# A change to a kernel

A Trainium2 kernel in Tile. Each change is traced through the code before it is run; then its result is given, and at the end why.

## The inputs

From the reference program:

~~~python
D_MODEL = 1024
BATCH = 1
SEQ = 1024
DEPTH = 1
RWKV_HEADS = 8
RWKV_HD = 64
RWKV_W = RWKV_HEADS * RWKV_HD
DECAY_LORA = 64
ICLR_LORA = 64
VRES_LORA = 32
GATE_LORA = 128
LNX_EPS = 64e-5
SB_HEADS = 8
SB_HD = 64
SB_W = SB_HEADS * SB_HD
SB_BLOCK = 128
MEM_LEN = 256
MEM_HEADS = 4
MEM_HD = 128
MEM_W = MEM_HEADS * MEM_HD
N_BRANCH = 3
BRANCH_W = 512
D_FF = 2816
CONV_W = 3
NORM_EPS = 1e-6
RWKV_SPLITS = (RWKV_W, RWKV_W, RWKV_W, DECAY_LORA, ICLR_LORA, GATE_LORA)
RWKV_COLS = sum(RWKV_SPLITS)
IN_COLS = RWKV_COLS + 3 * SB_W + MEM_W + N_BRANCH * D_MODEL
kernel_name = "hybrid_rwkv7_stickbreak_memxattn_convffn"
~~~

The reference program's inputs, by name, type and shape:

~~~text
x: float32 [1, 1024, 1024]
mem: float32 [1, 256, 1024]
norm1_g: float32 [1, 1024]
w_in: float32 [1, 1024, 6912]
shift_mu: float32 [1, 1792]
decay_w0: float32 [1, 512]
decay_w2: float32 [1, 64, 512]
iclr_a0: float32 [1, 512]
iclr_a2: float32 [1, 64, 512]
gate_g2: float32 [1, 128, 512]
k_k: float32 [1, 512]
k_a: float32 [1, 512]
r_k: float32 [1, 8, 64]
lnx_g: float32 [1, 512]
lnx_b: float32 [1, 512]
vres_v0: float32 [0, 512]
vres_v1: float32 [0, 512, 32]
vres_v2: float32 [0, 32, 512]
sb_q_norm_g: float32 [1, 64]
sb_k_norm_g: float32 [1, 64]
mem_norm_g: float32 [1, 1024]
w_mem_kv: float32 [1, 1024, 1024]
mem_q_norm_g: float32 [1, 128]
mem_k_norm_g: float32 [1, 128]
w_branch: float32 [1, 3, 512, 1024]
w_out: float32 [1, 1024, 1024]
norm2_g: float32 [1, 1024]
w_up: float32 [1, 1024, 5632]
conv_w: float32 [1, 3, 5632]
conv_b: float32 [1, 5632]
w_down: float32 [1, 2816, 1024]
~~~

## The kernel

This version passes the check below. Parts that the changes do not touch are left out, as marked.

~~~python
import itertools
import math
from contextlib import ExitStack
import numpy as np
import concourse.bass as bass
import concourse.tile as tile
from concourse import mybir
from concourse._compat import with_exitstack
F32 = mybir.dt.float32
F32R = mybir.dt.float32r
BF16 = mybir.dt.bfloat16
AF = mybir.ActivationFunctionType
ALU = mybir.AluOpType
AX = mybir.AxisListType
T = 1024
D = 1024
C = 64
NC = T // C
NG = NC // 2
FF = 2816
NF = FF // 128
MEM = 256
SBD = 64
OFF = 19.4
EXPM = math.exp(-0.5)
PCOLS = {}
_n = 0
for _name, _w in (
    ("g1", 8), ("mu", 14), ("w0", 4), ("a0", 4), ("k_k", 4), ("k_a", 4), ("r_k", 4),
    ("lnx_g", 4), ("lnx_b", 4), ("sbq", 1), ("sbk", 1), ("memg", 8), ("memq", 1),
    ("memk", 1), ("g2", 8), ("cw0", 44), ("cw1", 44), ("cw2", 44), ("cb", 44),
):
    PCOLS[_name] = (_n, _w)
    _n += _w
NPAR = _n
KON = {}
_n = 0
for _name, _w in (("ident", 128), ("blk", 128), ("ones", 128), ("mm", 128), ("ind", 2), ("sb", 128)):
    KON[_name] = (_n, _w)
    _n += _w
NKON = _n
class Trunk:
    def __init__(self, ctx, tc, I, out, dbg=None):
        self.ctx, self.tc, self.nc, self.I, self.out = ctx, tc, tc.nc, I, out
        self.dbg = dbg or {}
        self.uid = 0
    def nm(self, s):
        self.uid += 1
        return f"{s}_{self.uid}"
    def t4(self, tag="w4", dt=F32, n=1024):
        return self.pool_w.tile([128, n], dt, name=self.nm(tag), tag=tag, bufs=self.bufs_w[tag])
    def ps(self, tag="g"):
        return self.pool_ps.tile([128, 512], F32, name=self.nm(tag), tag=tag, bufs=self.bufs_p[tag])
    def small(self, tag, shape, dt=F32, bufs=2):
        return self.pool_s.tile(shape, dt, name=self.nm(tag), tag=tag, bufs=bufs)
    def par(self, name, i=0, n=1):
        o, _ = PCOLS[name]
        return self.params[:, o + i : o + i + n]
    def split_w(self, src):
        nc = self.nc
        raw = self.pool_wt.tile([128, 1024], F32, name=self.nm("wr"), tag="wr", bufs=2)
        nc.sync.dma_start(raw, src)
        hi = self.pool_wt.tile([128, 1024], F32R, name=self.nm("wh"), tag="wh", bufs=2)
        lo = self.pool_wt.tile([128, 1024], F32R, name=self.nm("wl"), tag="wl", bufs=2)
        nc.scalar.activation(hi, raw, AF.Copy)
        nc.gpsimd.tensor_tensor(lo, raw, hi.bitcast(F32), ALU.subtract)
        return hi, lo
    def mm3(self, outs, w, x, first, last):
        for pi, (a, b) in enumerate(((0, 0), (0, 1), (1, 0))):
            for h, o in enumerate(outs):
                self.nc.tensor.matmul(o, w[a], x[b][h], start=(first and pi == 0), stop=(last and pi == 2))
    def proj(self, src):
        w = self.split_w(src)
        out = [self.ps("mm"), self.ps("mm")]
        for k in range(8):
            ks = slice(k * 128, (k + 1) * 128)
            self.mm3(out, [a[:, ks] for a in w], self.xin(k), k == 0, k == 7)
        return out
    def transpose(self, out, in_):
        n = in_.shape[0]
        self.nc.tensor.transpose(out, in_, self.ident[:n, :n])
    def setup(self):
        nc, tc = self.nc, self.tc
        E = self.ctx.enter_context
        self.pool_c = E(tc.tile_pool(name="const", bufs=1))
        self.bufs_p = {"mm": 4, "g": 4}
        self.pool_ps = E(tc.tile_pool(name="psum", bufs=4, space=bass.MemoryType.PSUM))
        self.pool_d = E(tc.tile_pool(name="dram", bufs=1, space=bass.MemoryType.DRAM))
        self.pool_wt = E(tc.tile_pool(name="weights", bufs=2))
        self.pool_s = E(tc.tile_pool(name="small", bufs=2))
        self.kon = self.pool_c.tile([128, NKON], F32, name="kon")
        nc.sync.dma_start(self.kon, self.I["kon"])
        self.params = self.pool_c.tile([128, NPAR], F32, name="params")
        nc.sync.dma_start(self.params, self.I["params"])
        def kon(n):
            o, w = KON[n]
            return self.kon[:, o : o + w]
        self.ident, self.blk, self.ones = kon("ident"), kon("blk"), kon("ones")
        self.mm_mask, self.ind = kon("mm"), kon("ind")
        self.identb = self.pool_c.tile([128, 128], BF16, name="identb")
        nc.vector.tensor_copy(self.identb, self.ident)
        self.sbmask = self.pool_c.tile([128, 128], BF16, name="sbmask")
        nc.vector.tensor_scalar(self.sbmask, kon("sb"), -1e30, None, ALU.mult)
        self.half = self.pool_c.tile([128, 64], F32, name="half")
        nc.vector.memset(self.half, -0.5)
        self.offs = self.pool_c.tile([128, 2], F32, name="offs")
        nc.vector.memset(self.offs[:, 0:1], OFF)
        nc.vector.memset(self.offs[:, 1:2], -OFF)
        self.omm = self.pool_c.tile([128, 14], F32, name="omm")
        nc.vector.tensor_scalar(self.omm, self.par("mu", 0, 14), -1.0, 1.0, ALU.mult, ALU.add)
        self.omka = self.pool_c.tile([128, 4], F32, name="omka")
        nc.vector.tensor_scalar(self.omka, self.par("k_a", 0, 4), -1.0, 1.0, ALU.mult, ALU.add)
        self.scr = self.pool_d.tile([4, NG, 128, 1024], F32, name="scr")
        self.mad = self.pool_d.tile([128, 64, 64], F32, name="mad")
        self.vd = self.pool_d.tile([4, NG, 128, 128], F32, name="vd")
        self.td = self.pool_d.tile([4, NG, 64, 256], F32, name="td")
        self.yd = self.pool_d.tile([3, 4, 128, 1024], F32, name="yd")
        self.mrd = self.pool_d.tile([8, 128, 1024], F32, name="mrd")
        self.gsd = self.pool_d.tile([3, 8, 128, 1024], F32, name="gsd")
        self.x2d = self.pool_d.tile([8, 128, 1024], F32, name="x2d")
        self.khd = self.pool_d.tile([128, 1024], F32, name="khd")
        self.vmd = self.pool_d.tile([128, 1024], F32, name="vmd")
        self.ggd = self.pool_d.tile([4, 2, 128, 1024], F32, name="ggd")
    def rsqrt(self, out, ss, n, scale, eps):
        nc = self.nc
        t = self.small("rs", [128, 16])
        nc.vector.tensor_scalar(t[:, :n], ss, scale, eps, ALU.mult, ALU.add)
        nc.gpsimd.tensor_tensor(out, t[:, :n], self.half[:, :n], ALU.pow)
    def load_x(self):
        nc = self.nc
        self.xhi, self.xlo, sqs = [], [], []
        for k in range(8):
            raw = self.t4("at")
            nc.sync.dma_start(raw[:, :1024], self.I["xT"][k * 128 : (k + 1) * 128, :])
            hi = self.pool_x.tile([128, 1024], F32R, name=f"xhi{k}")
            lo = self.pool_x.tile([128, 1024], F32R, name=f"xlo{k}")
            sq = self.t4("qk")
            nc.scalar.activation(hi, raw[:, :1024], AF.Copy, scale=self.par("g1", k))
            nc.vector.scalar_tensor_tensor(lo, raw[:, :1024], self.par("g1", k), hi.bitcast(F32), ALU.mult, ALU.subtract)
            nc.scalar.activation(sq[:, :1024], raw[:, :1024], AF.Square)
            self.xhi.append(hi)
            self.xlo.append(lo)
            sqs.append(sq)
        self.xin = lambda k: [[t[k][:, h * 512 : (h + 1) * 512] for h in range(2)] for t in (self.xhi, self.xlo)]
        pst = self.ps("g")
        for j in range(8):
            for k in range(8):
                nc.tensor.matmul(pst[:, j : j + 1], sqs[k][:, j * 128 : (j + 1) * 128], self.ones[:, 0:1], start=(k == 0), stop=(k == 7))
        self.rsc = self.pool_c.tile([128, 8], F32, name="rsc")
        self.rsqrt(self.rsc, pst[:, :8], 8, 1.0 / D, 1e-6)
        self.rbc = self.pool_x.tile([128, 1024], F32, name="rbc")
        ex = self.t4("at")
        for j in range(8):
            nc.scalar.activation(ex[:, j * 128 : (j + 1) * 128], self.ones, AF.Copy, scale=self.rsc[:, j : j + 1])
        for h in range(2):
            pt = self.ps("g")
            for j in range(4):
                self.transpose(pt[:, j * 128 : (j + 1) * 128], ex[:, (h * 4 + j) * 128 : (h * 4 + j + 1) * 128])
            nc.scalar.activation(self.rbc[:, h * 512 : (h + 1) * 512], pt, AF.Copy)
    def shifted(self, ti, tag="w4"):
        nc = self.nc
        pp = self.proj(self.I["w_in"][ti])
        pr = self.t4(n=1026)
        nc.vector.memset(pr[:, 0:1], 0.0)
        for h in range(2):
            nc.vector.tensor_tensor(pr[:, 1 + h * 512 : 1 + (h + 1) * 512], pp[h], self.rbc[:, h * 512 : (h + 1) * 512], ALU.mult)
        tmp = self.t4()
        nc.scalar.activation(tmp[:, :1024], pr[:, 0:1024], AF.Copy, scale=self.par("mu", ti))
        out = self.t4(tag, n=1024)
        nc.vector.scalar_tensor_tensor(out[:, :1024], pr[:, 1:1025], self.omm[:, ti : ti + 1], tmp[:, :1024], ALU.mult, ALU.add)
        return out
    def bcast_heads(self, f, tag="w4"):
        nc = self.nc
        ex = self.t4(tag)
# ... lines 175 to 179 left out
        for h in range(2):
            pt = self.ps("g")
            for j in range(4):
                self.transpose(pt[:, j * 128 : (j + 1) * 128], ex[:, (h * 4 + j) * 128 : (h * 4 + j + 1) * 128])
            out.append(pt)
        return out
    def head_ss(self, sq):
        nc = self.nc
        pst = self.ps("g")
        for j in range(8):
            nc.tensor.matmul(pst[:, 2 * j : 2 * j + 2], sq[:, j * 128 : (j + 1) * 128], self.ind, start=True, stop=True)
        return pst[:, :16]
    def c8(self, x):
        return x.rearrange("p (c s) -> p c s", c=8)
    def spill(self, p, h, o, src):
        self.nc.sync.dma_start(
            self.scr[p, h * 4 : h * 4 + 4, :, o : o + 256].rearrange("g q c -> q g c"),
            src[:, :1024].rearrange("q (g c) -> q g c", g=4),
        )
    def rwkv_lora(self):
        nc = self.nc
        self.lora = self.t4("A", n=1024)
        nc.sync.dma_start(self.lora, self.I["lora"])
        self.seg = self.t4("A", n=1024)
        nc.sync.dma_start(self.seg, self.I["seg"])
        self.wa = self.shifted(12, tag="A")
        nc.scalar.activation(self.wa[0:64, :1024], self.wa[0:64, :1024], AF.Tanh)
        self.sg = self.shifted(13, tag="A")
        nc.scalar.activation(self.sg[:, :1024], self.sg[:, :1024], AF.Sigmoid)
    def rwkv_proj(self, p, out):
        for i in range(3):
            out.append(self.shifted((4, 0, 8)[i] + p, tag="at"))
            yield
    def rwkv_prep(self, p, krv):
        nc = self.nc
        k, r, v = krv
        lora, wa = self.lora, self.wa
        cs = slice(p * 128, (p + 1) * 128)
        halves = [slice(0, 512), slice(512, 1024)]
        a, g = self.t4("qk"), self.t4("qk")
        for hs in halves:
            pa = self.ps("g")
            nc.tensor.matmul(pa, lora[64:128, cs], wa[64:128, hs], start=True, stop=True)
            nc.scalar.activation(a[:, hs], pa, AF.Sigmoid, bias=self.par("a0", p))
        for hs in halves:
            pgh = self.ps("g")
            nc.tensor.matmul(pgh, lora[:, 512 + p * 128 : 512 + (p + 1) * 128], self.sg[:, hs], start=True, stop=True)
            nc.scalar.activation(g[:, hs], pgh, AF.Copy)
        kp = self.t4("qk")
        nc.scalar.activation(kp, a, AF.Identity, scale=self.par("k_a", p), bias=self.omka[:, p : p + 1])
        nc.vector.tensor_tensor(kp, k, kp, ALU.mult)
        yield
        su, P = self.t4("qk"), self.t4("qk", n=1025)
        for hs in halves:
            pu = self.ps("g")
            nc.tensor.matmul(pu, lora[0:64, cs], wa[0:64, hs], start=True, stop=True)
            nc.scalar.activation(su[:, hs], pu, AF.Sigmoid, bias=self.par("w0", p))
        nc.scalar.activation(P[:, :1024], k, AF.Square, scale=self.par("k_k", p))
        pst = self.head_ss(P)
        mx = self.small("rs", [128, 16])
        nc.vector.tensor_scalar(mx, pst, 1e-24, None, ALU.max)
        inv = self.small("inv", [128, 16])
        nc.gpsimd.tensor_tensor(inv, mx, self.half[:, :16], ALU.pow)
        yield
        rk = self.t4("qk")
        nc.vector.scalar_tensor_tensor(rk, r, self.par("r_k", p), kp, ALU.mult, ALU.mult)
        vt = self.t4("qk")
        for h, hs in enumerate(halves):
            pt = self.ps("g")
# ... lines 249 to 253 left out
        for hs in halves:
            pb = self.ps("g")
            nc.tensor.matmul(pb, self.blk, rk[:, hs], start=True, stop=True)
            nc.vector.tensor_tensor(bon[:, hs], pb, v[:, hs], ALU.mult)
        nc.vector.scalar_tensor_tensor(bon, bon, self.par("lnx_b", p), g, ALU.add, ALU.mult)
        nc.sync.dma_start(self.ggd[p, 1], bon)
        nc.scalar.activation(g, g, AF.Copy, scale=self.par("lnx_g", p))
        nc.sync.dma_start(self.ggd[p, 0], g)
        yield
        cc = Q = su
        nc.vector.tensor_tensor_scan(cc, self.seg, su, 0.0, ALU.mult, ALU.add)
        nc.scalar.activation(P[:, 1:1025], cc, AF.Exp, scale=-EXPM, bias=self.offs[:, 0:1])
        pc = self.pc[p]
        nc.scalar.activation(pc, cc.rearrange("p (c s) -> p c s", c=NC)[:, :, 63], AF.Exp, scale=-EXPM)
        nc.scalar.activation(Q, cc, AF.Exp, scale=EXPM, bias=self.offs[:, 1:2])
# ... lines 269 to 316 left out
    def inverse(self):
        nc = self.nc
        X = self.inst
        for s in range(1, 63):
            n = 63 - s
            tmp = self.pool_a.tile([128, 1024], F32, name=self.nm("it"), tag="it")
            tv = tmp[:, : s * n].rearrange("p (j t) -> p j t", j=s)
            nc.vector.tensor_tensor(tv, X[:, 0:s, s : s + 1].to_broadcast([128, s, n]), X[:, s : s + 1, s + 1 : 64].to_broadcast([128, s, n]), ALU.mult)
            nc.vector.tensor_tensor(X[:, 0:s, s + 1 : 64], X[:, 0:s, s + 1 : 64], tv, ALU.add)
        nc.vector.memset(X.rearrange("p s t -> p (s t)")[:, 0 : 64 * 64 : 65], 1.0)
        for p in range(4):
            for h2 in range(2):
                for cc in range(2):
                    i0 = p * 32 + h2 * 16 + cc
                    nc.sync.dma_start(self.td[p, :, :, cc * 128 + h2 * 64 : cc * 128 + h2 * 64 + 64], X[i0 : i0 + 15 : 2])
    def stage2(self):
        nc = self.nc
        self.y = [self.t4("qk") for _ in range(4)]
        ut = self.pool_a.tile([128, 8, 128], F32, name="ut", tag="it")
        U = [[ut[:, 2 * p + i] for i in range(2)] for p in range(4)]
# ... lines 337 to 339 left out
        for g in range(NG):
            Ls, VTs = [], []
            for p in range(4):
                L = self.t4("at")
                nc.sync.dma_start(L[:, :1024], self.scr[p, g])
                VT = self.t4("qk", n=512)
# ... lines 346 to 349 left out
            for cc in range(2):
                for p in range(4):
                    c = 2 * g + cc
                    L, VT = Ls[p], VTs[p]
# ... lines 354 to 356 left out
                    M = L[:, 512 + cc * 256 : 512 + (cc + 1) * 256]
# ... lines 358 to 413 left out
    def sb_v(self):
        nc = self.nc
        self.v = [self.t4("A", n=1024) for _ in range(4)]
        for jg in range(2):
            out = [self.ps("mm"), self.ps("mm"), self.ps("mm"), self.ps("mm")]
            for kt in range(4):
                hi, lo = self.split_w(self.I["w_v"][kt])
                for kk in range(2):
                    k = kt * 2 + kk
                    w = slice(kk * 512, (kk + 1) * 512)
                    for j in range(4):
                        js = slice((jg * 4 + j) * 128, (jg * 4 + j + 1) * 128)
                        for pi, (a, b) in enumerate(((self.xhi, hi), (self.xlo, hi), (self.xhi, lo))):
                            nc.tensor.matmul(out[j], a[k][:, js], b[:, w], start=(k == 0 and pi == 0), stop=(k == 7 and pi == 2))
            for j in range(4):
                jj = jg * 4 + j
                nc.scalar.activation(self.v[jj // 2][:, (jj % 2) * 512 : (jj % 2 + 1) * 512], out[j], AF.Copy, scale=self.rsc[:, jj : jj + 1])
            yield
    def head_norm(self, pst, nh, width, fold):
# ... lines 433 to 441 left out
        return f
    def sb_qk(self, p, out):
        nc = self.nc
        pp = self.proj(self.I["w_in"][18 + p])
        sq, kr = self.t4(), self.t4()
        for h in range(2):
            hs = slice(h * 512, (h + 1) * 512)
            nc.scalar.activation(sq[:, hs], pp[h], AF.Square)
            nc.scalar.activation(kr[:, hs], pp[h], AF.Copy, scale=self.par("sbk"))
        fk = self.head_norm(self.head_ss(sq), 2, SBD, 1.0)
        yield
        bc = self.bcast_heads(fk)
        khi, klo = self.t4("qk", F32R, 1024), self.t4("qk", F32R, 1024)
        for h in range(2):
            hs = slice(h * 512, (h + 1) * 512)
            nc.vector.tensor_tensor(kr[:, hs], kr[:, hs], bc[h], ALU.mult)
            nc.scalar.activation(khi[:, hs], kr[:, hs], AF.Copy)
            nc.vector.tensor_tensor(klo[:, hs], kr[:, hs], khi[:, hs].bitcast(F32), ALU.subtract)
        pp = self.proj(self.I["w_in"][14 + p])
        sq = self.t4()
        qhi, qlo = self.t4("qk", F32R, 1024), self.t4("qk", F32R, 1024)
        for h in range(2):
            hs = slice(h * 512, (h + 1) * 512)
            nc.scalar.activation(sq[:, hs], pp[h], AF.Square)
            nc.scalar.activation(qhi[:, hs], pp[h], AF.Copy, scale=self.par("sbq"))
            nc.vector.scalar_tensor_tensor(qlo[:, hs], pp[h], self.par("sbq"), qhi[:, hs].bitcast(F32), ALU.mult, ALU.subtract)
        f = self.head_norm(self.head_ss(sq), 2, SBD, SBD ** -0.5)
        nf = self.small("nf", [128, 16])
        nc.vector.tensor_scalar(nf, f, -1.0, None, ALU.mult)
        out.extend((qhi, qlo, khi, klo, f, nf))
        yield
    def sb_attn(self, p, qk):
        nc = self.nc
        qhi, qlo, khi, klo, f, nf = qk
        units = [(half, h2, half * 4 + bb) for half in range(2) for h2 in range(2) for bb in range(4)]
        st = {}
        def front(u):
            half, h2, b = units[u]
            q = slice(h2 * 64, h2 * 64 + 64)
            W = (b + 1) * 128
            ts = slice(b * 128, (b + 1) * 128)
            sn, sp = self.t4("at", n=1024), self.t4("at", n=1024)
            for w0 in range(0, W, 512):
                w1 = min(w0 + 512, W)
                pz = self.ps("g")
                last = w1 == W
                for pi, (x, z) in enumerate(((qhi, khi), (qhi, klo), (qlo, khi))):
                    nc.tensor.matmul(pz[:, : w1 - w0], x[q, ts], z[q, w0:w1], start=(pi == 0), stop=(pi == 2 and not last))
                if last:
                    nc.tensor.matmul(pz[:, w1 - w0 - 128 : w1 - w0], self.identb, self.sbmask, start=False, stop=True)
                i = 2 * b + h2
                nc.scalar.activation(sn[:, w0:w1], pz[:, : w1 - w0], AF.Sigmoid, scale=nf[:, i : i + 1])
                nc.scalar.activation(sp[:, w0:w1], pz[:, : w1 - w0], AF.Sigmoid, scale=f[:, i : i + 1])
            nc.vector.tensor_tensor_scan(sn[:, :W][:, ::-1], sn[:, :W][:, ::-1], sp[:, :W], 1.0, ALU.mult, ALU.bypass)
            nc.vector.tensor_tensor(sp[:, : W - 1], sp[:, : W - 1], sn[:, 1:W], ALU.mult)
            st[u] = (sn, sp)
        def back(u):
            half, h2, b = units[u]
            q = slice(h2 * 64, h2 * 64 + 64)
            W = (b + 1) * 128
            at, sp = st.pop(u)
            if h2 == 0 and b % 4 == 0:
                st["py"] = self.ps("mm")
            py = st["py"]
            for w0 in range(0, W, 512):
                w1 = min(w0 + 512, W)
                pt = self.ps("g")
                for o in range(w0, w1, 128):
                    self.transpose(pt[:, o - w0 : o - w0 + 128], sp[:, o : o + 128])
                nc.scalar.activation(at[:, w0:w1], pt[:, : w1 - w0], AF.Copy)
            for j in range(b + 1):
                vo = (j % 2) * 512 + p * 128 + h2 * 64
                nc.tensor.matmul(
                    py[q, (b % 4) * 128 : (b % 4 + 1) * 128], self.v[j // 2][:, vo : vo + 64], at[:, j * 128 : (j + 1) * 128],
                    start=(j == 0), stop=(j == b))
            if h2 == 1 and b % 4 == 3:
                hs = slice(half * 512, (half + 1) * 512)
                y = self.t4("ys", n=512)
                nc.scalar.activation(y, py, AF.Copy)
                nc.sync.dma_start(self.yd[1, p, :, hs], y)
                if "ys" in self.dbg:
                    nc.sync.dma_start(self.dbg["ys"][p * 128 : (p + 1) * 128, hs], y)
        SK = 2
        for u in range(len(units) + SK):
            if u < len(units):
                front(u)
            if u >= SK:
                back(u - SK)
            yield
    def mem_kv(self):
        nc = self.nc
        mhi, mlo, sqs = [], [], []
# ... lines 534 to 555 left out
        def mx(t, k, cs):
            o = (k % 4) * 256
            return t[k // 4][:, o + cs.start : o + cs.stop]
        vm = self.t4()
        pv = [self.ps("mm"), self.ps("mm")]
# ... lines 561 to 573 left out
        sq, kr = self.t4(), self.t4()
# ... lines 575 to 577 left out
            pk = self.ps("mm")[:, :256]
# ... lines 579 to 606 left out
    def mem_load(self):
        nc = self.nc
        kr, self.vm = self.t4("A"), self.t4("A")
        self.kx = [self.t4("A", F32R), self.t4("A", F32R)]
        nc.sync.dma_start(kr, self.khd)
        nc.sync.dma_start(self.vm, self.vmd)
        nc.scalar.activation(self.kx[0], kr, AF.Copy)
        nc.vector.tensor_tensor(self.kx[1], kr, self.kx[0].bitcast(F32), ALU.subtract)
    def mem_q(self, h, out):
        nc = self.nc
        pp = self.proj(self.I["w_in"][26 + h])
        sq = self.t4()
        qhi, qlo = self.t4("qk", F32R), self.t4("qk", F32R)
        for i in range(2):
            hs = slice(i * 512, (i + 1) * 512)
            nc.scalar.activation(sq[:, hs], pp[i], AF.Square)
            nc.scalar.activation(qhi[:, hs], pp[i], AF.Copy, scale=self.par("memq"))
            nc.vector.scalar_tensor_tensor(qlo[:, hs], pp[i], self.par("memq"), qhi[:, hs].bitcast(F32), ALU.mult, ALU.subtract)
        pst = self.ps("g")
        for j in range(8):
            nc.tensor.matmul(pst[:, j : j + 1], sq[:, j * 128 : (j + 1) * 128], self.ones[:, 0:1], start=True, stop=True)
        f = self.head_norm(pst, 1, 128, 128 ** -0.5)
        out.extend((qhi, qlo, f))
        yield
# ... lines 631 to 667 left out
            py = self.ps("mm")
# ... lines 669 to 677 left out
    def split_y(self, ys):
        nc = self.nc
        hi = self.pool_a.tile([128, 4, 1024], F32R, name=self.nm("yhi"), tag="inst")
# ... lines 681 to 687 left out
    def load_y(self, b):
        ys = []
        for k in range(4):
            y = self.t4("w4")
            self.nc.sync.dma_start(y, self.yd[b, k])
            ys.append(y)
        return self.split_y(ys)
    def gate(self, b, d):
        nc = self.nc
        pp = self.proj(self.I["w_in"][30 + b * 8 + d])
        g = self.t4()
        for h in range(2):
            hs = slice(h * 512, (h + 1) * 512)
            nc.vector.tensor_tensor(g[:, hs], pp[h], self.rbc[:, hs], ALU.mult)
        nc.scalar.activation(g, g, AF.Sigmoid)
        return g
    def branch_mm(self, b, d, w, y):
        out = [self.ps("mm"), self.ps("mm")]
        for k in range(4):
            ks = slice(k * 256 + (d % 2) * 128, k * 256 + (d % 2) * 128 + 128)
            self.mm3(out, [a[:, ks] for a in w], [[y[k][i][:, h * 512 : (h + 1) * 512] for h in range(2)] for i in range(2)], k == 0, k == 3)
        return out
    def gate_store(self, b, ds):
        for d in ds:
            g = self.gate(b, d)
            self.nc.sync.dma_start(self.gsd[b, d], g)
            self.stored.add((b, d))
            yield
    def gate_get(self, b, d):
        if (b, d) not in self.stored:
            return self.gate(b, d)
        g = self.t4()
        self.nc.sync.dma_start(g, self.gsd[b, d])
        return g
    def branch(self, b, first):
        nc = self.nc
        y = self.load_y(b)
        for d in range(8):
            g = self.gate_get(b, d)
            if d % 2 == 0:
                w = self.split_w(self.I["w_br"][b, d // 2])
            pp = self.branch_mm(b, d, w, y)
            for h in range(2):
                hs = slice(h * 512, (h + 1) * 512)
                nc.vector.tensor_tensor(g[:, hs], pp[h], g[:, hs], ALU.mult)
            if not first:
                o = self.t4()
                nc.sync.dma_start(o, self.mrd[d])
                nc.gpsimd.tensor_tensor(g, g, o, ALU.add)
            nc.sync.dma_start(self.mrd[d], g)
            yield
    def branch_last(self):
        nc = self.nc
        y = self.split_y(self.yT)
        self.mg = [[[self.pool_l.tile([128, 2, 512], F32R, name=f"mg{i}_{h}_{k}", tag="l4") for k in range(4)] for h in range(2)] for i in range(2)]
        for d in range(8):
# ... lines 744 to 747 left out
            nc.sync.dma_start(o, self.mrd[d])
            pp = self.branch_mm(0, d, w, y)
            for h in range(2):
                hs = slice(h * 512, (h + 1) * 512)
                nc.vector.tensor_tensor(g[:, hs], pp[h], g[:, hs], ALU.mult)
                nc.vector.tensor_tensor(g[:, hs], g[:, hs], o[:, hs], ALU.add)
                hi = self.mg[0][h][d // 2][:, d % 2]
                nc.scalar.activation(hi, g[:, hs], AF.Copy)
                nc.vector.tensor_tensor(self.mg[1][h][d // 2][:, d % 2], g[:, hs], hi.bitcast(F32), ALU.subtract)
    def r4(self, tag="r4", dt=F32, n=1024):
        return self.pool_r.tile([128, n], dt, name=self.nm(tag), tag=tag, bufs=self.bufs_r[tag])
    def out_proj(self):
        nc = self.nc
        wo = []
        for k in range(8):
            raw = self.pool_wt.tile([128, 1024], F32, name=self.nm("wr"), tag="wr", bufs=2)
            nc.sync.dma_start(raw, self.I["w_out"][k])
            hi, lo = self.r4(dt=F32R), self.r4(dt=F32R)
            nc.scalar.activation(hi, raw, AF.Copy)
            nc.gpsimd.tensor_tensor(lo, raw, hi.bitcast(F32), ALU.subtract)
            wo.append((hi, lo))
        self.h2 = [[], []]
        for half in range(2):
            for i in range(2):
                self.h2[i].append([
                    (self.pool_l if half else self.pool_h).tile([128, 2, 512], F32R, name=f"h2_{i}_{half}_{k}", tag="l4") for k in range(4)])
            for tq in range(4):
                tt = half * 4 + tq
                tl = slice(tq * 128, (tq + 1) * 128)
                pp = [self.ps("mm"), self.ps("mm")]
                for k in range(8):
                    self.mm3(pp, [self.mg[i][half][k // 2][:, k % 2, tl] for i in range(2)],
                             [[wo[k][i][:, n * 512 : (n + 1) * 512] for n in range(2)] for i in range(2)], k == 0, k == 7)
                x = self.r4("x2")
                nc.sync.dma_start(x, self.I["x"][tt * 128 : (tt + 1) * 128, :])
                for n in range(2):
                    ns = slice(n * 512, (n + 1) * 512)
                    nc.vector.tensor_tensor(x[:, ns], pp[n], x[:, ns], ALU.add)
                nc.sync.dma_start(self.x2d[tt], x)
                if "x2" in self.dbg:
                    nc.sync.dma_start(self.dbg["x2"][tt * 128 : (tt + 1) * 128, :], x)
                sq = self.r4("x2")
                ss = self.small("ss2", [128, 1])
                nc.scalar.activation(sq, x, AF.Square, accum_out=ss)
                rs = self.small("rs2", [128, 1])
                self.rsqrt(rs, ss, 1, 1.0 / D, 1e-6)
                nc.scalar.activation(sq, x, AF.Copy, scale=rs)
                for kb in range(2):
                    pt = self.ps("g")
                    for kk in range(4):
                        k = kb * 4 + kk
                        self.transpose(pt[:, kk * 128 : (kk + 1) * 128], sq[:, k * 128 : (k + 1) * 128])
                    for kk in range(4):
                        k = kb * 4 + kk
                        src = pt[:, kk * 128 : (kk + 1) * 128]
                        hi = self.h2[0][half][k // 2][:, k % 2, tl]
                        nc.scalar.activation(hi, src, AF.Copy, scale=self.par("g2", k))
                        nc.vector.scalar_tensor_tensor(self.h2[1][half][k // 2][:, k % 2, tl], src, self.par("g2", k), hi.bitcast(F32), ALU.mult, ALU.subtract)
        self.xin = lambda k: [[self.h2[i][h][k // 2][:, k % 2] for h in range(2)] for i in range(2)]
    def conv(self, ti):
        nc = self.nc
        pp = self.proj(self.I["w_up"][ti])
        u, c = self.r4("u", n=1026), self.r4("cv")
        nc.vector.memset(u[:, 0:2], 0.0)
        for h in range(2):
            hs = slice(h * 512, (h + 1) * 512)
            nc.scalar.activation(u[:, 2 + h * 512 : 2 + (h + 1) * 512], pp[h], AF.Copy)
            nc.scalar.activation(c[:, hs], pp[h], AF.Identity, scale=self.par("cw2", ti), bias=self.par("cb", ti))
        nc.vector.scalar_tensor_tensor(c, u[:, 1:1025], self.par("cw1", ti), c, ALU.mult, ALU.add)
        nc.vector.scalar_tensor_tensor(c, u[:, 0:1024], self.par("cw0", ti), c, ALU.mult, ALU.add)
        return c
    def ffn(self):
        nc = self.nc
        acc = []
        for tt in range(8):
            a = self.pool_l.tile([128, 1024], F32, name=f"acc{tt}", tag="l4")
            nc.sync.dma_start(a, self.x2d[tt])
            acc.append(a)
        G = 2
        for g in range(NF // G):
            act, wd = [], []
            for i in range(G):
                f = g * G + i
                cg = self.conv(f)
                cv = self.conv(NF + f)
                sg = self.r4("cv")
                nc.scalar.activation(sg, cg, AF.Sigmoid)
                nc.vector.tensor_tensor(cg, cg, sg, ALU.mult)
                nc.vector.tensor_tensor(cg, cg, cv, ALU.mult)
                hi, lo = self.r4("act", F32R), self.r4("act", F32R)
                nc.scalar.activation(hi, cg, AF.Copy)
                nc.vector.tensor_tensor(lo, cg, hi.bitcast(F32), ALU.subtract)
                act.append((hi, lo))
            for i in range(G):
                f = g * G + i
                raw = self.pool_wt.tile([128, 1024], F32, name=self.nm("wr"), tag="wr", bufs=2)
                nc.sync.dma_start(raw, self.I["w_down"][f])
                hi, lo = self.r4("wd", F32R), self.r4("wd", F32R)
                nc.scalar.activation(hi, raw, AF.Copy)
                nc.gpsimd.tensor_tensor(lo, raw, hi.bitcast(F32), ALU.subtract)
                wd.append((hi, lo))
            for tt in range(8):
                tl = slice(tt * 128, (tt + 1) * 128)
                pp = [self.ps("g"), self.ps("g")]
                for i in range(G):
                    self.mm3(pp, [a[:, tl] for a in act[i]], [[w[:, n * 512 : (n + 1) * 512] for n in range(2)] for w in wd[i]], i == 0, i == G - 1)
                for n in range(2):
                    ns = slice(n * 512, (n + 1) * 512)
                    nc.vector.tensor_tensor(acc[tt][:, ns], pp[n], acc[tt][:, ns], ALU.add)
                if g == NF // G - 1:
                    nc.sync.dma_start(self.out[0, tl, :], acc[tt])
    def weave(self, main, filler, ratio, off=300):
        acc = 0.0
        it = iter(main)
        while True:
            with self.tc.high_priority(offset=off):
                if next(it, self) is self:
                    return
            acc += ratio
            while acc >= 1.0:
                acc -= 1.0
                next(filler, None)
    def run(self):
        nc, tc = self.nc, self.tc
        self.setup()
        sx, sw, sl, sr = ExitStack(), ExitStack(), ExitStack(), ExitStack()
        self.pool_x = sx.enter_context(tc.tile_pool(name="xp", bufs=1))
        self.pool_a = sw.enter_context(tc.tile_pool(name="ap", bufs=1, side="right"))
        self.bufs_w = {"w4": 3, "A": 4, "qk": 8, "at": 6, "ys": 1}
        self.pc = [self.pool_a.tile([128, NC], F32, name=f"pc{p}") for p in range(4)]
        self.inst = self.pool_a.tile([128, 64, 64], F32, name="inst", tag="inst")
        self.stored = set()
        self.rsc2 = self.pool_c.tile([128, 8], F32, name="rsc2")
        drain = lambda g: [None for _ in g]
        chain = itertools.chain
        self.pool_w = sw.enter_context(tc.tile_pool(name="w1", bufs=1, side="right"))
        self.load_x()
        nc.vector.tensor_tensor(self.rsc2, self.rsc, self.rsc, ALU.mult)
        self.rwkv_lora()
        krv, qk, mq = ([[] for _ in range(4)] for _ in range(3))
        drain(self.rwkv_proj(0, krv[0]))
        for p in range(4):
            f = self.rwkv_proj(p + 1, krv[p + 1]) if p < 3 else self.sb_v()
            self.weave(self.rwkv_prep(p, krv[p]), f, 0.3)
            drain(f)
        drain(self.sb_qk(0, qk[0]))
        for p in range(4):
            f = self.sb_qk(p + 1, qk[p + 1]) if p < 3 else chain(self.mem_kv(), self.mem_q(0, mq[0]))
            self.weave(self.sb_attn(p, qk[p]), f, 0.25 if p < 3 else 0.5)
            drain(f)
        self.inverse()
        self.mem_load()
        for h in range(4):
            f = self.mem_q(h + 1, mq[h + 1]) if h < 3 else self.gate_store(1, range(0, 2))
            self.weave(self.mem_attn(h, mq[h]), f, 0.5)
            drain(f)
        f = chain(self.branch(1, True), self.branch(2, False), self.gate_store(0, range(8)))
        for _ in range(2):
            next(f)
        self.weave(self.stage2(), f, 0.2)
        with tc.high_priority(offset=300):
            self.group_norm()
        drain(f)
        sx.close()
        self.pool_l = sl.enter_context(tc.tile_pool(name="l4", bufs=16))
        self.branch_last()
        sw.close()
        self.bufs_r = {"r4": 16, "x2": 2, "u": 2, "cv": 4, "act": 6, "wd": 6}
        self.pool_h = sr.enter_context(tc.tile_pool(name="h2", bufs=8, side="right"))
        with tc.tile_pool(name="r4", bufs=16, side="right") as self.pool_r:
            self.out_proj()
        with tc.tile_pool(name="ff", bufs=2, side="right") as self.pool_r:
# ... lines 920 to 922 left out
def layout(inputs):
    f = lambda a: np.ascontiguousarray(np.asarray(a))
    g = {k: np.asarray(v) for k, v in inputs.items()}
    col = lambda a, n: a.reshape(n, 128).T
    w_in = g["w_in"][0]
    cw = g["conv_w"][0]
    par = np.concatenate([
        col(g["norm1_g"][0], 8), col(g["shift_mu"][0], 14), col(g["decay_w0"][0], 4), col(g["iclr_a0"][0], 4),
        col(g["k_k"][0], 4), col(g["k_a"][0], 4), col(g["r_k"][0].reshape(-1), 4), col(g["lnx_g"][0], 4), col(g["lnx_b"][0], 4),
        np.tile(g["sb_q_norm_g"][0], 2)[:, None], np.tile(g["sb_k_norm_g"][0], 2)[:, None], col(g["mem_norm_g"][0], 8),
        g["mem_q_norm_g"][0][:, None], g["mem_k_norm_g"][0][:, None], col(g["norm2_g"][0], 8),
        col(cw[0], 44), col(cw[1], 44), col(cw[2], 44), col(g["conv_b"][0], 44)], axis=1)
    i = np.arange(128)
    kon = np.zeros((128, NKON), np.float32)
    def put(n, a):
        o, w = KON[n]
        kon[:, o : o + w] = a
    put("ident", np.eye(128))
    put("blk", (i[:, None] // 64 == i[None, :] // 64))
    put("ones", 1.0)
    s, t = (i % 64)[:, None], (i % 64)[None, :]
    mm = np.where(i[None, :] < 64, s <= t, s < t)
    put("mm", mm)
    put("ind", (i[:, None] // 64 == np.arange(2)[None, :]))
    tiles = lambda w, n: w.reshape(8, 128, n, 128).transpose(2, 1, 0, 3).reshape(n, 128, 1024)
    put("sb", (i[:, None] <= i[None, :]))
    rows = lambda w: w.reshape(4, 2, 128, 512).transpose(0, 2, 1, 3).reshape(4, 128, 1024)
    wkv = g["w_mem_kv"][0]
    return {
        "x": f(g["x"][0]),
        "xT": f(g["x"][0].T),
        "memT": f(g["mem"][0].T.reshape(8, 128, MEM).transpose(1, 0, 2).reshape(128, 8 * MEM)),
        "params": f(par),
        "kon": kon,
        "seg": f(np.broadcast_to((np.arange(1024) % 64 > 0).astype(np.float32), (128, 1024))),
        "w_in": f(tiles(w_in, 54)),
# ... lines 959 to 967 left out
def build(nc, arrays, dbg_shapes=None):
    I = {k: nc.dram_tensor(f"in_{k}_dram", a.shape, mybir.dt.from_np(a.dtype), kind="ExternalInput").ap() for k, a in arrays.items()}
    out = nc.dram_tensor("out_0_dram", (1, T, D), F32, kind="ExternalOutput").ap()
    dbg = {k: nc.dram_tensor(f"dbg_{k}", s, F32, kind="ExternalOutput").ap() for k, s in (dbg_shapes or {}).items()}
    with tile.TileContext(nc) as tc, ExitStack() as ctx:
        Trunk(ctx, tc, I, out, dbg).run()
def kernel(**inputs):
    import concourse.bacc as bacc
    from concourse.bass_utils import run_bass_kernel_spmd
    arrays = layout(inputs)
    nc = bacc.Bacc("TRN2", target_bir_lowering=False, num_devices=1)
    build(nc, arrays)
    r = run_bass_kernel_spmd(nc, [{f"in_{k}_dram": a for k, a in arrays.items()}], core_ids=[0])
    return r.results[0]["out_0_dram"]
~~~

## The check

Each version is built for the chip and then run in the instruction-level simulator with its race detector on. The run must end, and the outputs must be finite and agree with the reference within bounds. A version can fail by a data race, a semaphore race, a deadlock, NaN or inf, wrong values, a read of memory that it has not written, or a refusal by the build. The simulator fills memory that was never written with NaN and refuses most reads of bytes that still belong to an earlier tile. Tile gives a tile its slot at its first write; tiles of one tag take their slots in the order in which the code first writes them, while other ready work may be reordered; a deadlock over slots is found when the kernel is built. The race detector takes semaphore waits and drains, with what follows from them, as order. Queue order serves between TensorE's matmuls and transposes, except in the row-tile case below; on another engine it does not order a compute instruction's write after an earlier compute instruction's read, whatever the distance. It also counts as data races, when nothing orders them, two engines on one PSUM bank and 32-partition quadrant, reads included; two matmuls from different row tiles of one tiling mode into one bank and quadrant; and two Pool instructions in which different Q7 cores both read or both write the same 16 partitions, the cores being counted from each operand's start partition. A wait on an engine's compute instruction covers its earlier compute instructions. Most reads of SBUF or PSUM bytes last written under another tensor's name are refused, padding included.

## Change 1, to the kernel above

~~~diff
--- before.py
+++ after.py
@@ -56,15 +56,19 @@
     def par(self, name, i=0, n=1):
         o, _ = PCOLS[name]
         return self.params[:, o + i : o + i + n]
+    def load_w(self, src):
+        raw = self.pool_wt.tile([128, 1024], F32, name=self.nm("wr"), tag="wr", bufs=2)
+        self.nc.sync.dma_start(raw, src)
+        return raw
+    def split_raw(self, raw, hi, lo):
+        self.nc.scalar.activation(hi, raw, AF.Copy)
+        self.nc.gpsimd.tensor_tensor(lo, raw, hi.bitcast(F32), ALU.subtract)
+        return hi, lo
     def split_w(self, src):
-        nc = self.nc
-        raw = self.pool_wt.tile([128, 1024], F32, name=self.nm("wr"), tag="wr", bufs=2)
-        nc.sync.dma_start(raw, src)
+        raw = self.load_w(src)
         hi = self.pool_wt.tile([128, 1024], F32R, name=self.nm("wh"), tag="wh", bufs=2)
         lo = self.pool_wt.tile([128, 1024], F32R, name=self.nm("wl"), tag="wl", bufs=2)
-        nc.scalar.activation(hi, raw, AF.Copy)
-        nc.gpsimd.tensor_tensor(lo, raw, hi.bitcast(F32), ALU.subtract)
-        return hi, lo
+        return self.split_raw(raw, hi, lo)
     def mm3(self, outs, w, x, first, last):
         for pi, (a, b) in enumerate(((0, 0), (0, 1), (1, 0))):
             for h, o in enumerate(outs):
@@ -89,27 +93,13 @@
         self.pool_wt = E(tc.tile_pool(name="weights", bufs=2))
         self.pool_s = E(tc.tile_pool(name="small", bufs=2))
         self.kon = self.pool_c.tile([128, NKON], F32, name="kon")
-        nc.sync.dma_start(self.kon, self.I["kon"])
         self.params = self.pool_c.tile([128, NPAR], F32, name="params")
         nc.sync.dma_start(self.params, self.I["params"])
         def kon(n):
             o, w = KON[n]
             return self.kon[:, o : o + w]
         self.ident, self.blk, self.ones = kon("ident"), kon("blk"), kon("ones")
-        self.mm_mask, self.ind = kon("mm"), kon("ind")
-        self.identb = self.pool_c.tile([128, 128], BF16, name="identb")
-        nc.vector.tensor_copy(self.identb, self.ident)
-        self.sbmask = self.pool_c.tile([128, 128], BF16, name="sbmask")
-        nc.vector.tensor_scalar(self.sbmask, kon("sb"), -1e30, None, ALU.mult)
-        self.half = self.pool_c.tile([128, 64], F32, name="half")
-        nc.vector.memset(self.half, -0.5)
-        self.offs = self.pool_c.tile([128, 2], F32, name="offs")
-        nc.vector.memset(self.offs[:, 0:1], OFF)
-        nc.vector.memset(self.offs[:, 1:2], -OFF)
-        self.omm = self.pool_c.tile([128, 14], F32, name="omm")
-        nc.vector.tensor_scalar(self.omm, self.par("mu", 0, 14), -1.0, 1.0, ALU.mult, ALU.add)
-        self.omka = self.pool_c.tile([128, 4], F32, name="omka")
-        nc.vector.tensor_scalar(self.omka, self.par("k_a", 0, 4), -1.0, 1.0, ALU.mult, ALU.add)
+        self.mm_mask, self.ind, self.sbk = kon("mm"), kon("ind"), kon("sb")
         self.scr = self.pool_d.tile([4, NG, 128, 1024], F32, name="scr")
         self.mad = self.pool_d.tile([128, 64, 64], F32, name="mad")
         self.vd = self.pool_d.tile([4, NG, 128, 128], F32, name="vd")
@@ -121,33 +111,71 @@
         self.khd = self.pool_d.tile([128, 1024], F32, name="khd")
         self.vmd = self.pool_d.tile([128, 1024], F32, name="vmd")
         self.ggd = self.pool_d.tile([4, 2, 128, 1024], F32, name="ggd")
+    def consts(self):
+        nc = self.nc
+        self.half = self.pool_c.tile([128, 16], F32, name="half")
+        nc.vector.memset(self.half, -0.5)
+        self.offs = self.pool_c.tile([128, 2], F32, name="offs")
+        nc.vector.memset(self.offs[:, 0:1], OFF)
+        nc.vector.memset(self.offs[:, 1:2], -OFF)
+        self.omm = self.pool_c.tile([128, 14], F32, name="omm")
+        nc.vector.tensor_scalar(self.omm, self.par("mu", 0, 14), -1.0, 1.0, ALU.mult, ALU.add)
+        self.omka = self.pool_c.tile([128, 4], F32, name="omka")
+        nc.vector.tensor_scalar(self.omka, self.par("k_a", 0, 4), -1.0, 1.0, ALU.mult, ALU.add)
+        self.identb = self.pool_c.tile([128, 128], BF16, name="identb")
+        nc.vector.tensor_copy(self.identb, self.ident)
+        self.sbmask = self.pool_c.tile([128, 128], BF16, name="sbmask")
+        nc.vector.tensor_scalar(self.sbmask, self.sbk, -1e30, None, ALU.mult)
     def rsqrt(self, out, ss, n, scale, eps):
         nc = self.nc
         t = self.small("rs", [128, 16])
         nc.vector.tensor_scalar(t[:, :n], ss, scale, eps, ALU.mult, ALU.add)
         nc.gpsimd.tensor_tensor(out, t[:, :n], self.half[:, :n], ALU.pow)
-    def load_x(self):
-        nc = self.nc
-        self.xhi, self.xlo, sqs = [], [], []
+    def startup(self):
+        nc = self.nc
+        self.xhi, self.xlo, sqs, ws = [], [], [], []
+        first = (12, 13, 4)
         for k in range(8):
+            if k < 6 and k % 2 == 0:
+                raww = self.load_w(self.I["w_in"][first[k // 2]])
             raw = self.t4("at")
-            nc.sync.dma_start(raw[:, :1024], self.I["xT"][k * 128 : (k + 1) * 128, :])
+            nc.sync.dma_start(raw, self.I["xT"][k * 128 : (k + 1) * 128, :])
             hi = self.pool_x.tile([128, 1024], F32R, name=f"xhi{k}")
             lo = self.pool_x.tile([128, 1024], F32R, name=f"xlo{k}")
-            sq = self.t4("qk")
-            nc.scalar.activation(hi, raw[:, :1024], AF.Copy, scale=self.par("g1", k))
-            nc.vector.scalar_tensor_tensor(lo, raw[:, :1024], self.par("g1", k), hi.bitcast(F32), ALU.mult, ALU.subtract)
-            nc.scalar.activation(sq[:, :1024], raw[:, :1024], AF.Square)
+            nc.scalar.activation(hi, raw, AF.Copy, scale=self.par("g1", k))
+            nc.vector.scalar_tensor_tensor(lo, raw, self.par("g1", k), hi.bitcast(F32), ALU.mult, ALU.subtract)
             self.xhi.append(hi)
             self.xlo.append(lo)
+            if k < 6 and k % 2 == 0:
+                if k < 4:
+                    hi = self.pool_wt.tile([128, 1024], F32R, name=self.nm("wh"), tag="wh", bufs=2)
+                    lo = self.pool_wt.tile([128, 1024], F32R, name=self.nm("wl"), tag="wl", bufs=2)
+                else:
+                    hi, lo = self.t4(dt=F32R), self.t4(dt=F32R)
+                ws.append(self.split_raw(raww, hi, lo))
+            sq = self.t4("qk")
+            nc.scalar.activation(sq, raw, AF.Square)
             sqs.append(sq)
+        nc.sync.dma_start(self.kon, self.I["kon"])
+        self.lora = self.t4("A")
+        nc.sync.dma_start(self.lora, self.I["lora"])
+        self.seg = self.t4("A")
+        nc.sync.dma_start(self.seg, self.I["seg"])
         self.xin = lambda k: [[t[k][:, h * 512 : (h + 1) * 512] for h in range(2)] for t in (self.xhi, self.xlo)]
+        pps = [[self.ps(t), self.ps(t)] for t in ("mm", "mm", "g")]
+        for k in range(8):
+            ks = slice(k * 128, (k + 1) * 128)
+            for w, pp in zip(ws, pps):
+                self.mm3(pp, [a[:, ks] for a in w], self.xin(k), k == 0, k == 7)
         pst = self.ps("g")
         for j in range(8):
             for k in range(8):
                 nc.tensor.matmul(pst[:, j : j + 1], sqs[k][:, j * 128 : (j + 1) * 128], self.ones[:, 0:1], start=(k == 0), stop=(k == 7))
+        self.consts()
         self.rsc = self.pool_c.tile([128, 8], F32, name="rsc")
         self.rsqrt(self.rsc, pst[:, :8], 8, 1.0 / D, 1e-6)
+        self.rsc2 = self.pool_c.tile([128, 8], F32, name="rsc2")
+        nc.vector.tensor_tensor(self.rsc2, self.rsc, self.rsc, ALU.mult)
         self.rbc = self.pool_x.tile([128, 1024], F32, name="rbc")
         ex = self.t4("at")
         for j in range(8):
@@ -157,9 +185,14 @@
             for j in range(4):
                 self.transpose(pt[:, j * 128 : (j + 1) * 128], ex[:, (h * 4 + j) * 128 : (h * 4 + j + 1) * 128])
             nc.scalar.activation(self.rbc[:, h * 512 : (h + 1) * 512], pt, AF.Copy)
-    def shifted(self, ti, tag="w4"):
-        nc = self.nc
-        pp = self.proj(self.I["w_in"][ti])
+        self.wa = self.shifted(12, "A", pps[0])
+        nc.scalar.activation(self.wa[0:64], self.wa[0:64], AF.Tanh)
+        self.sg = self.shifted(13, "A", pps[1])
+        nc.scalar.activation(self.sg, self.sg, AF.Sigmoid)
+        return self.shifted(4, "at", pps[2])
+    def shifted(self, ti, tag, pp=None):
+        nc = self.nc
+        pp = pp or self.proj(self.I["w_in"][ti])
         pr = self.t4(n=1026)
         nc.vector.memset(pr[:, 0:1], 0.0)
         for h in range(2):
@@ -196,18 +229,8 @@
             self.scr[p, h * 4 : h * 4 + 4, :, o : o + 256].rearrange("g q c -> q g c"),
             src[:, :1024].rearrange("q (g c) -> q g c", g=4),
         )
-    def rwkv_lora(self):
-        nc = self.nc
-        self.lora = self.t4("A", n=1024)
-        nc.sync.dma_start(self.lora, self.I["lora"])
-        self.seg = self.t4("A", n=1024)
-        nc.sync.dma_start(self.seg, self.I["seg"])
-        self.wa = self.shifted(12, tag="A")
-        nc.scalar.activation(self.wa[0:64, :1024], self.wa[0:64, :1024], AF.Tanh)
-        self.sg = self.shifted(13, tag="A")
-        nc.scalar.activation(self.sg[:, :1024], self.sg[:, :1024], AF.Sigmoid)
     def rwkv_proj(self, p, out):
-        for i in range(3):
+        for i in range(len(out), 3):
             out.append(self.shifted((4, 0, 8)[i] + p, tag="at"))
             yield
     def rwkv_prep(self, p, krv):
@@ -760,24 +783,29 @@
         nc = self.nc
         wo = []
         for k in range(8):
-            raw = self.pool_wt.tile([128, 1024], F32, name=self.nm("wr"), tag="wr", bufs=2)
-            nc.sync.dma_start(raw, self.I["w_out"][k])
-            hi, lo = self.r4(dt=F32R), self.r4(dt=F32R)
-            nc.scalar.activation(hi, raw, AF.Copy)
-            nc.gpsimd.tensor_tensor(lo, raw, hi.bitcast(F32), ALU.subtract)
-            wo.append((hi, lo))
+            wo.append(self.split_raw(self.load_w(self.I["w_out"][k]), self.r4(dt=F32R), self.r4(dt=F32R)))
         self.h2 = [[], []]
         for half in range(2):
             for i in range(2):
                 self.h2[i].append([
                     (self.pool_l if half else self.pool_h).tile([128, 2, 512], F32R, name=f"h2_{i}_{half}_{k}", tag="l4") for k in range(4)])
-            for tq in range(4):
+            pre = []
+            if half == 0:
+                pre = [[self.ps(t), self.ps(t)] for t in ("mm", "mm", "g", "g")]
+                for k in range(8):
+                    for tq in range(4):
+                        self.mm3(pre[tq], [self.mg[i][0][k // 2][:, k % 2, tq * 128 : (tq + 1) * 128] for i in range(2)],
+                                 [[wo[k][i][:, n * 512 : (n + 1) * 512] for n in range(2)] for i in range(2)], k == 0, k == 7)
+            for tq in (2, 3, 0, 1) if pre else range(4):
                 tt = half * 4 + tq
                 tl = slice(tq * 128, (tq + 1) * 128)
-                pp = [self.ps("mm"), self.ps("mm")]
-                for k in range(8):
-                    self.mm3(pp, [self.mg[i][half][k // 2][:, k % 2, tl] for i in range(2)],
-                             [[wo[k][i][:, n * 512 : (n + 1) * 512] for n in range(2)] for i in range(2)], k == 0, k == 7)
+                if pre:
+                    pp = pre[tq]
+                else:
+                    pp = [self.ps("mm"), self.ps("mm")]
+                    for k in range(8):
+                        self.mm3(pp, [self.mg[i][half][k // 2][:, k % 2, tl] for i in range(2)],
+                                 [[wo[k][i][:, n * 512 : (n + 1) * 512] for n in range(2)] for i in range(2)], k == 0, k == 7)
                 x = self.r4("x2")
                 nc.sync.dma_start(x, self.I["x"][tt * 128 : (tt + 1) * 128, :])
                 for n in range(2):
@@ -824,7 +852,7 @@
             nc.sync.dma_start(a, self.x2d[tt])
             acc.append(a)
         G = 2
-        for g in range(NF // G):
+        def up(g):
             act, wd = [], []
             for i in range(G):
                 f = g * G + i
@@ -839,13 +867,9 @@
                 nc.vector.tensor_tensor(lo, cg, hi.bitcast(F32), ALU.subtract)
                 act.append((hi, lo))
             for i in range(G):
-                f = g * G + i
-                raw = self.pool_wt.tile([128, 1024], F32, name=self.nm("wr"), tag="wr", bufs=2)
-                nc.sync.dma_start(raw, self.I["w_down"][f])
-                hi, lo = self.r4("wd", F32R), self.r4("wd", F32R)
-                nc.scalar.activation(hi, raw, AF.Copy)
-                nc.gpsimd.tensor_tensor(lo, raw, hi.bitcast(F32), ALU.subtract)
-                wd.append((hi, lo))
+                wd.append(self.split_raw(self.load_w(self.I["w_down"][g * G + i]), self.r4("wd", F32R), self.r4("wd", F32R)))
+            return act, wd
+        def down(g, act, wd):
             for tt in range(8):
                 tl = slice(tt * 128, (tt + 1) * 128)
                 pp = [self.ps("g"), self.ps("g")]
@@ -856,6 +880,11 @@
                     nc.vector.tensor_tensor(acc[tt][:, ns], pp[n], acc[tt][:, ns], ALU.add)
                 if g == NF // G - 1:
                     nc.sync.dma_start(self.out[0, tl, :], acc[tt])
+        prev = up(0)
+        for g in range(1, NF // G + 1):
+            cur = up(g) if g < NF // G else None
+            down(g - 1, *prev)
+            prev = cur
     def weave(self, main, filler, ratio, off=300):
         acc = 0.0
         it = iter(main)
@@ -877,28 +906,27 @@
         self.pc = [self.pool_a.tile([128, NC], F32, name=f"pc{p}") for p in range(4)]
         self.inst = self.pool_a.tile([128, 64, 64], F32, name="inst", tag="inst")
         self.stored = set()
-        self.rsc2 = self.pool_c.tile([128, 8], F32, name="rsc2")
         drain = lambda g: [None for _ in g]
         chain = itertools.chain
         self.pool_w = sw.enter_context(tc.tile_pool(name="w1", bufs=1, side="right"))
-        self.load_x()
-        nc.vector.tensor_tensor(self.rsc2, self.rsc, self.rsc, ALU.mult)
-        self.rwkv_lora()
         krv, qk, mq = ([[] for _ in range(4)] for _ in range(3))
+        krv[0].append(self.startup())
         drain(self.rwkv_proj(0, krv[0]))
         for p in range(4):
             f = self.rwkv_proj(p + 1, krv[p + 1]) if p < 3 else self.sb_v()
             self.weave(self.rwkv_prep(p, krv[p]), f, 0.3)
             drain(f)
         drain(self.sb_qk(0, qk[0]))
+        gates = chain(self.gate_store(1, range(8)), self.gate_store(2, range(4)))
+        take = lambda n: itertools.islice(gates, n)
         for p in range(4):
-            f = self.sb_qk(p + 1, qk[p + 1]) if p < 3 else chain(self.mem_kv(), self.mem_q(0, mq[0]))
-            self.weave(self.sb_attn(p, qk[p]), f, 0.25 if p < 3 else 0.5)
+            f = chain(self.sb_qk(p + 1, qk[p + 1]), take(2)) if p < 3 else chain(self.mem_kv(), self.mem_q(0, mq[0]), take(1))
+            self.weave(self.sb_attn(p, qk[p]), f, 0.22 if p < 3 else 0.5)
             drain(f)
         self.inverse()
         self.mem_load()
         for h in range(4):
-            f = self.mem_q(h + 1, mq[h + 1]) if h < 3 else self.gate_store(1, range(0, 2))
+            f = chain(self.mem_q(h + 1, mq[h + 1]), take(1)) if h < 3 else take(2)
             self.weave(self.mem_attn(h, mq[h]), f, 0.5)
             drain(f)
         f = chain(self.branch(1, True), self.branch(2, False), self.gate_store(0, range(8)))
~~~

### Trace

1. The hunks, in order.
- `load_w`/`split_raw` are factored out of `split_w`; tags wr, wh, wl keep 2 slots.
- `setup` loses the kon DMA and the constants; `consts` builds them later, and `half` shrinks from 64 to 16 columns.
- `load_x` becomes `startup`: three projections (12, 13, 4) accumulate k-outer into mm, mm, g pairs. The third weight pair sits in w4. lora, seg, wa, sg and rsc2 move in.
- `shifted` takes `pp`; `rwkv_proj` starts at `len(out)`.
- `out_proj`: half 0 runs k-outer over four pairs, using mm 4 and g 4, evacuated in order 2, 3, 0, 1.
- `ffn`: up(g) is written before down(g-1); tags act and wd keep 6 slots.
- `run`: twelve gates are spread over sb_attn and mem_attn; ratio 0.25 becomes 0.22.

2. Are constants read before they are written? `self.ident, self.blk, self.ones = kon(...)` only make views. Up to `nc.sync.dma_start(self.kon, self.I["kon"])` the loop reads only `par("g1", k)`, from params, whose DMA stays in `setup`. `ones` is first read by the pst matmuls, after the kon DMA in code. `self.consts()` precedes `rsqrt` (half) and every `shifted` (omm). offs, omka, identb and sbmask are read from rwkv_prep on. Each read follows a write of the same tile, so Tile makes the dependency.

3. Is `half` wide enough? `rsqrt` uses `self.half[:, :n]` beside `t` of 16 columns, with n = 8 or 1 in print; rwkv_prep uses `:16`. head_norm, mem_kv and group_norm are partly or wholly left out, so their widths cannot be read. A temporary of [128, 16] in `rsqrt` limits every caller that goes through it to 16. Nothing printed exceeds that.

4. Startup loop, slots by hand.
- k=0: wr slot 1, at slot 1, xhi0/xlo0 appended, and only then are `hi, lo` rebound to wh/wl. The appended objects are the x tiles, so the rebinding does no harm.
- k=2: wr, wh, wl second slots.
- k=4: the third wr tile reuses the slot freed by the first split; hi, lo take 2 of 3 w4 slots.
- k=7: the eighth sq takes the eighth qk slot. The eight raws pass through 6 at slots; each is free after hi, lo and sq have read it.
`ws` has three entries, matching `pps`.

5. PSUM in startup. The pps pairs hold 4 mm banks and 2 g banks; pst is the third g. The rbc loop wants two `pt`: the first takes the fourth g. Could the second be stuck behind pps[2], which is only evacuated by `shifted(4, ...)`, a reader of rbc? That would be a cycle if slots rotated strictly. The allocator takes a slot from a free pool, and pst is released once `rsqrt` has read it; the first pt is released after its ACT copy. Neither waits on rbc being complete, so a bank comes free.

6. Accumulation flags. mm3 interleaves three projections, each output in its own bank, with start only at k==0 and pi==0. The Trainium skill's PSUM page says a first_mm matmul clears has_written over the bank and quadrants it writes, not other banks; so interleaving across banks loses no sums. pst's eight columns share a bank but run their groups one after another, each complete before the next start.

7. w4 after the matmuls: shifted(12) needs pr and tmp. One w4 slot is free for pr; tmp waits for the third weight pair, whose readers are matmuls that need only xhi/xlo. No link back to rbc. A tiles: lora, seg, wa, sg make exactly 4. sb_v's v tiles come later as before. `pp or self.proj(...)`: a two-element list is true.

8. `rwkv_proj(0, krv[0])`: the list has one entry, so range(1, 3) gives tiles 0 and 8; startup supplied tile 4, which is k. The order k, r, v holds. For p+1 the list is empty when the generator starts, and the range is evaluated once, so its own appends do not shorten it.

9. Gates. Takes: 2+2+2 over p=0..2, 1 at p=3, 1+1+1 over h=0..2, 2 at h=3, total 12 = 8+4. `gate_store` adds to `stored` before its yield, so the twelfth counts although the generator is not resumed. Is a gsd entry ever read unwritten? `gate_get` checks `stored` while building; (2,4..7) fall back to `gate`. Each of rbc and w4 is live then: rbc closes with `sx.close()`, later. Each gate takes two mm and one w4; a gate follows the completed sb_qk or mem_q in its chain. With py holding one mm bank, three remain. In the weave, 18 × 0.22 = 3.96 gives 3 filler steps: both sb_qk yields and one gate; drain does the rest. mem_attn's body is partly left out.

10. out_proj. Half 0 needs all 8 banks at once: mm, mm, g, g pairs are 4 + 4. Then tq=2 is first: its g pair is read by two adds and freed, and its two `pt` g tiles use them. tq=3 likewise; tq=0 and 1 then have g free and release mm before half 1 asks for it. Had 0 come first, pt would need a g bank while both g pairs were still held; the order 2, 3, 0, 1 avoids that. wo fills 16 r4 slots, and `split_raw` gets hi then lo. h2 of half 1 reuses the slots of mg half 0, whose last readers are all in `pre`.

11. ffn: does up(1) before down(0) overfill? Each up makes 4 act and 4 wd tiles; two live groups want 8 of each, with 6 slots. Act: up(0) takes 1-4, up(1) i=0 takes 5-6, and the i=1 hi must wait for tile 1, released by down(0), which is written later in the code. Is that a cycle? down(0) needs act and wd of group 0 (all written in slots 1-4), acc tiles, and g banks. It first-writes only tag g, and no up writes tag g: conv uses mm. So nothing in down(0) waits on the stalled tile. The same for wd: tiles 7 and 8 wait for down(0); wr tiles stalled behind them are not needed by down(0). Other ready work may be reordered past the stalled write, so down(0) runs, frees 4 + 4, and up(1) ends.

12. Middle trip g=5: up(5) holds 2 of its 4 while group 4 holds 4; down(4) again needs only g and acc. Could up(6)'s convs wedge it? They wait in order for wr, wh, wl, mm, u and cv; none is a tag that down(4) writes. Last trip g=11: cur is None, `down(10, *prev)` runs and its `g == NF // G - 1` stores all eight output tiles. acc adds stay in order g=0..10 through the same tile.

13. New operands: F32R tiles in tag w4 are 4-byte and smaller than its 1026-column slots; GpSimd's subtract touches only SBUF; PSUM readers are ACT and DVE. Space does not grow: `half` shrinks and no tag gains slots.

14. Weighing: no certain fault. The riskiest point is the act/wd overcommit of step 11, closed by `pp = [self.ps("g"), self.ps("g")]` in down, which shares no tag with the stalled writes. What is left is whether the hidden group_norm uses a wider `half`. The forecast is that the version passes.

Verdict before the run: it passes the check (chance of passing: 77 in 100).

### Result

The version passed the check.

## Why change 1 passed

A near version deadlocked:

~~~text
DeadlockException: Deadlock detected!
Tile wr_1735_10747 (needed by I-10748, InstDMACopy from kernel.py::61) is waiting for a slot of tag 'wr' of pool 'weights' (bufs=2); all of that tag's slots are held by wr_1718_10609, wr_1725_10674.
Tile wh_1719_10611 (needed by I-10613, InstActivation from kernel.py::64) is waiting for a slot of tag 'wh' of pool 'weights' (bufs=2); all of that tag's slots are held by wh_1702_10473, wh_1709_10538.
Tile g_1642_9944 (needed by I-9945, InstMatmult from kernel.py::85) is waiting for a slot of tag 'g' of pool 'psum' (bufs=4); all of that tag's slots are held by g_1633_9735, g_1634_9736, g_1635_9737, g_1636_9738.
[cut]
~~~

From that version to this one:

~~~diff
--- before.py
+++ after.py
@@ -797,5 +797,5 @@
                         self.mm3(pre[tq], [self.mg[i][0][k // 2][:, k % 2, tq * 128 : (tq + 1) * 128] for i in range(2)],
                                  [[wo[k][i][:, n * 512 : (n + 1) * 512] for n in range(2)] for i in range(2)], k == 0, k == 7)
-            for tq in range(4):
+            for tq in (2, 3, 0, 1) if pre else range(4):
                 tt = half * 4 + tq
                 tl = slice(tq * 128, (tq + 1) * 128)
~~~

The tight place is half 0 of `out_proj`. `pre = [[self.ps(t), self.ps(t)] for t in ("mm", "mm", "g", "g")]` fills all eight PSUM banks. Each row tile then needs a "g" bank for `pt`, and `bufs_p` gives "g" four.

`for tq in (2, 3, 0, 1) if pre else range(4):` starts with a pair that sits in "g". Its two adds into `x` free both banks, and its two `pt` tiles can use them. Rows 0 and 1 then find "g" free.

The near version used `range(4)`. Its message shows `g_1642_9944` waiting while `g_1633_9735` to `g_1636_9738` hold every slot: the first `pt` of row 0 against `pre[2]` and `pre[3]`. The name counter agrees: after 1636 come x, sq, ss2, rs2 and rs, then 1642.

Rows 2 and 3 cannot step ahead to free those banks. Tag "x2" has two slots and is first written in code order. Row 0's `sq` keeps its slot until the transposes into `pt` have read it; row 1's `sq` waits for that slot, and row 2's `x`, which the freeing adds need, stands behind it. The wr and wh waits are likely downstream. The rules come from Tile's slot order and the message; the cycle through "x2" comes from the code.

On a chip. No chip run of this version is shown, and a pass in the simulator leaves that open.

The trace in hindsight. The forecast was right. Step 10 decided it: it counted 4 + 4 banks, showed row 2 freeing its own "g" pair, and named the failure of starting at row 0, which the near run then showed. It left out why rows 2 and 3 could not run ahead: the two "x2" slots.

One clause of step 9 is too wide: at h=3 the filler is `take(2)` alone, so those two gates follow no mem_q in their chain; nothing rests on it. 

Step 14 placed the main risk in act/wd; recounted, two groups want 8 of each against 6 slots, and `down` first-writes only "g", which `up` never does. The pass settles that doubt, the second `pt` of step 5, and the width of `half` for the left-out code of `head_norm`, `mem_kv` and `group_norm`, which step 3 left open.

To carry over. When a change holds every bank of a PSUM tag across a loop that also needs scratch from that tag, check that the first trip frees a bank before it asks for one, and whether a small SBUF tag written in code order keeps later trips from freeing it first.
